# A change to a kernel

A Trainium2 kernel in raw Bass. Each change is traced through the code before it is run; then its result is given, and at the end why.

## The inputs

From the reference program:

~~~python
D_MODEL = 2048
BATCH = 1
SEQ = 256
DEPTH = 1
CONV_CH = 1024
CONV_K = 31
N_HEADS = 8
QK_NOPE = 128
QK_ROPE = 64
V_HEAD = 128
QK_HEAD = QK_NOPE + QK_ROPE
Q_LORA = 768
KV_LORA = 512
ATTN_CH = N_HEADS * V_HEAD
MIX_WIDTH = CONV_CH + ATTN_CH
IN_COLS = 2 * CONV_CH + Q_LORA + KV_LORA + QK_ROPE
ROPE_THETA = 10000.0
Q_BLOCK = 128
D_FF = ((8 * D_MODEL // 3 + 255) // 256) * 256
EPS = 1e-6
MIX_WIDTH_2 = D_MODEL
HEAD_DIM = 128
ATTN_WIDTH = MIX_WIDTH_2 // 2
ATTN_HEADS = ATTN_WIDTH // HEAD_DIM
KV_HEADS = 2
GQA_GROUP = ATTN_HEADS // KV_HEADS
WINDOW = 128
ATTN_BLOCK = 128
GLA_WIDTH = MIX_WIDTH_2 - ATTN_WIDTH
GLA_HEADS = 4
GLA_KEY_WIDTH = GLA_WIDTH // 2
GLA_DK = GLA_KEY_WIDTH // GLA_HEADS
GLA_DV = GLA_WIDTH // GLA_HEADS
GLA_DECAY_RANK = 16
GLA_GATE_NORMALIZER = 16.0
GLA_CHUNK = 64
D_FF_2 = 5632
CONV_WIDTH = 3
NORM_EPS = 1e-6
IN_TOTAL = sum(IN_WIDTHS)
_drawn_inputs = setup_inputs
def setup_inputs(seed=0):
    out = dict(first_inputs(seed))
    for name, value in second_inputs(seed + 1).items():
        if name != "x":
            out[name + "_2"] = value
    return out
def setup_inputs(seed=0):
    import zlib
    import numpy as np
    out = dict(_drawn_inputs(seed))
    spreads = {}
    factors = {'conv_ln_b': 3.958,
     'norm1_g_2': 5.277,
     'attn_q_norm_g_2': 8.0,
     'attn_k_norm_g_2': 8.0,
     'attn_sink_2': 8.0,
     'gla_ba_fwd_2': 7.547,
     'gla_ba_bwd_2': 7.451,
     'gla_out_norm_g_2': 8.0,
     'norm2_g_2': 5.915,
     'conv_b_2': 6.333}
    for name, (base, spread) in spreads.items():
        noise = np.random.default_rng([zlib.crc32(name.encode()), seed]).standard_normal(out[name].shape)
        drawn = base * np.exp(spread * noise) if base else spread * noise
        out[name] = __import__('jax').numpy.asarray(drawn.astype(out[name].dtype))
    for name, factor in factors.items():
        out[name] = (out[name] * factor).astype(out[name].dtype)
    return out
~~~

## The kernel

This version passes the check below. Parts that the changes do not touch are left out, as marked.

~~~python
from contextlib import ExitStack
import numpy as np
import concourse.bass as bass
from concourse import mybir
F32 = mybir.dt.float32
F32R = mybir.dt.float32r
I32 = mybir.dt.int32
ALU = mybir.AluOpType
ACT = mybir.ActivationFunctionType
X = mybir.AxisListType.X
P = 128
SEQ = 256
# ... lines 13 to 15 left out
NB = 512
EPS = 1e-6
RING = 4
# ... lines 19 to 33 left out
DFF = 5632
FC = DFF // P
FB = DFF // NB
# ... lines 37 to 39 left out
GH, DK, DV, RANK, CHUNK = 4, 128, 256, 16, 64
# ... lines 41 to 54 left out
SHAPES = []
def _phase(blocks, tiles, width):
    start = len(SHAPES)
    SHAPES.extend([(kc, width(b)) for b in range(blocks) for kc in tiles])
# ... lines 59 to 71 left out
T_FF1 = _phase(2 * FB, [2] * 8, lambda b: NB)
# ... lines 73 to 78 left out
T_FF2 = _phase(2 * FB, [2] * 8, lambda b: NB)
# ... lines 80 to 84 left out
SUM_AT = {(0, 6): 0, (0, 8): 1, (0, 11): 2, (0, 14): 3, (0, 16): 4,
          (1, 6): 5, (1, 8): 6, (1, 10): 7, (1, 13): 8, (1, 15): 9, (1, 18): 10, (2, 12): 11}
SUM_PAIRS = [7, 10, 13, 15, 17] + [7, 9, 12, 14, 16, 3, 18]
SUMS1 = len(SEVEN[0])
def seven_count(q, p):
    return sum(len(SEVEN[i]) for i in range(q)) + sum(i < p for i in SEVEN[q])
def sum_index(q, p):
    return SUM_PAIRS.index(p) if q == 0 else SUM_PAIRS.index(p, SUMS1)
def dn_tile(q, p, b):
# ... lines 94 to 99 stand in the diff
F_XT1, F_LAT, F_MIX1, F_XT2, F_FF1 = 0, 8, 13, 21, 29
F_XT3 = F_FF1
F_MIX2, F_XT4 = F_XT3 + 8, F_XT3 + 16
def tp_bank(F):
    return 4 + (F + (2 if F >= F_XT3 else 0)) % 4
GAINS = [("pre_mix_norm", KD), ("q_norm", QC), ("kv_norm", KVC), ("conv_b", CC), ("conv_ln_g", CC),
         ("conv_ln_b", CC), ("conv_out_norm", CC), ("attn_out_norm", CC), ("pre_ffn_norm", KD),
         ("norm1_g_2", KD), ("norm2_g_2", KD)]
# ... lines 108 to 113 left out
def build(nc, a, out):
    ctx = ExitStack()
    with ctx:
# ... lines 117 to 123 left out
        def sem(name):
            return ctx.enter_context(nc.semaphore(name))
# ... lines 126 to 130 left out
        raw = sb("raw", [P, RING, 2, NB])
        w_hi = sb("w_hi", [P, RING, 2, NB], F32R)
        w_lo = sb("w_lo", [P, RING, 2, NB], F32R)
# ... lines 134 to 202 left out
        prod_s = stage[:, 1].rearrange("p c s -> p (c s)").rearrange("p (t n) -> p t n", t=TOK)
        raw_s = gate_s
        prod_T = stage[:, 2]
        cg, cval = stage[:, 1], stage[:, 2]
        a_s = attn1[:, :, 0:NB]
        sg_s = attn1[:, :, NB:2 * NB]
        kpe = attn1[:, :, 0:3 * ROPE]
        pos = kpeT[:, 0, 0:TOK].bitcast(I32)
# ... lines 211 to 216 stand in the diff
            sem("params_landed"), sem("late_landed"), sem("grow_landed"), sem("out_landed"))
        rows_landed = sem("rows_landed")
        ident_ready, consts_ready, masks_ready = sem("ident_ready"), sem("consts_ready"), sem("masks_ready")
        rows_T, gains_ready = sem("rows_T"), sem("gains_ready")
        dve_step, act_step, pool_step = sem("dve_step"), sem("act_step"), sem("pool_step")
        ms_ready, rstd_ready, sq_done = sem("ms_ready"), sem("rstd_ready"), sem("sq_done")
        u_ready, cu_ready, cu_free = sem("u_ready"), sem("cu_ready"), sem("cu_free")
        conv_first, conv_tap = sem("conv_first"), sem("conv_tap")
        trig_arg, trig_abs, trig_done = sem("trig_arg"), sem("trig_abs"), sem("trig_done")
        at_T, at_qk, at_S, at_max, at_exp, at_PT, at_pT, at_PV, at_out = (
            sem("at_T"), sem("at_qk"), sem("at_S"), sem("at_max"), sem("at_exp"), sem("at_PT"), sem("at_pT"),
            sem("at_PV"), sem("at_out"))
        rope_ready, kpe_ready = sem("rope_ready"), sem("kpe_ready")
        qpe_half, qpe_T, qpe_copied = sem("qpe_half"), sem("qpe_T"), sem("qpe_copied")
        ln_mm, ln_dve, ln_act = sem("ln_mm"), sem("ln_dve"), sem("ln_act")
        mix_conv, conv_hi, y_ready = sem("mix_conv"), sem("conv_hi"), sem("y_ready")
        conv_silu, ln_centre, ln_square = sem("conv_silu"), sem("ln_centre"), sem("ln_square")
        first_hi, first_chunk = sem("first_hi"), sem("first_chunk")
        first_half, row_sq0 = sem("first_half"), sem("row_sq0")
        row_sq, row_y, x_new = sem("row_sq"), sem("row_y"), sem("x_new")
        ct_center, ct_free, cg_silu, prod_ready, aT_hi_ready, aT_ready, conv2_step = (
            sem("ct_center"), sem("ct_free"), sem("cg_silu"), sem("prod_ready"),
            sem("aT_hi_ready"), sem("aT_ready"), sem("conv2_step"))
        gate_turned, value_turned = sem("gate_turned"), sem("value_turned")
        comb_ready, comb_hi, comb_split, comb_used = sem("comb_ready"), sem("comb_hi"), sem("comb_split"), sem("comb_used")
        sums_ready, sums_hi, sums_split = sem("sums_ready"), sem("sums_hi"), sem("sums_split")
        ff_sums_ready, ff_sums_hi, ff_sums_split = sem("ff_sums_ready"), sem("ff_sums_hi"), sem("ff_sums_split")
        ff_ready, ff_hi, ff_split, ff_used = sem("ff_ready"), sem("ff_hi"), sem("ff_split"), sem("ff_used")
        ff_copied, ff_step, ff_added, ff_value = sem("ff_copied"), sem("ff_step"), sem("ff_added"), sem("ff_value")
        first_copied, extra_free, extra_in = sem("first_copied"), sem("extra_free"), sem("extra_in")
        turned, turn_rounded, turn_split = sem("turned"), sem("turn_rounded"), sem("turn_split")
        gl_mm, gl_act, gl_dve = sem("gl_mm"), sem("gl_act"), sem("gl_dve")
        fac_diff, fac_exp, fac_ready = sem("fac_diff"), sem("fac_exp"), sem("fac_ready")
        g_AT, g_at, g_KT, g_kt, g_SS, g_st, g_O, g_o = (
            sem("g_AT"), sem("g_at"), sem("g_KT"), sem("g_kt"), sem("g_SS"), sem("g_st"), sem("g_O"), sem("g_o"))
        mix2_ready, gate2_ready = sem("mix2_ready"), sem("gate2_ready")
        qk_normed, at_sum, half_added = sem("qk_normed"), sem("at_sum"), sem("half_added")
# ... lines 254 to 260 left out
        def a_sum(k, i):
            hi, lo = sum_slot(k)
            return hi[:, i, :], lo[:, i, :]
# ... lines 264 to 271 left out
        w_in2, w_out2, w_up2, w_down2 = (chunks(a["w_in_2"]), chunks(a["w_out_2"]), chunks(a["w_up_2"]),
# ... lines 273 to 276 left out
        def cols(n, w=NB):
            return bass.ts(n, w)
        def in_sbuf(eng, B, base=0):
            eng.wait_ge(gemm_free[B % 2], base + B // 2 + 1)
# ... lines 281 to 294 left out
        def _(sp):
            x_in = a["x"][0].rearrange("(t p) n -> p t n", p=P)
            def gain_loads(lo, hi):
                n = sum(k for _, k in GAINS[1:lo])
                for name, k in GAINS[lo:hi]:
                    sp.dma_start(rows[n:n + k, 0, :], a[name].rearrange("o (c p) -> (o c) p", p=P)).then_inc(params_landed, 16)
                    n += k
            def conv_loads():
                taps = a["conv_w"][0].rearrange("k (c p) -> (k c) p", p=P)
                sp.dma_start(rows[:, 1, :], taps[0:P, :]).then_inc(params_landed, 16)
                sp.dma_start(rows[0:TAPS * CC - P, 2, :], taps[P:TAPS * CC, :]).then_inc(params_landed, 16)
# ... lines 306 to 308 left out
                sp.dma_start(rows[0:2 * FC, 6, :], a["conv_b_2"].rearrange("o (c p) -> (o c) p", p=P)).then_inc(params_landed, 16)
            def other_loads():
                sp.dma_start(invf[:], a["inv_freq"].to_broadcast([P, 96])).then_inc(params_landed, 16)
                sp.dma_start(pos, a["positions"].rearrange("o (t p) -> p (o t)", p=P),
                             allow_slow_non_contiguous=True).then_inc(params_landed, 16)
                sp.dma_start(sinkb[:], a["attn_sink_2"].to_broadcast([P, HEADS])).then_inc(params_landed, 16)
            def load(c0, step, w, k0, at):
                kc, width = SHAPES[c0]
                s = c0 % RING
                if c0 >= RING:
                    sp.wait_ge(lo_ready, c0 - RING + 1 + step)
                sp.dma_start(raw[:, s, :kc, :width], w[:, k0:k0 + kc, at]).then_inc(raw_landed[s], 16)
            def load_block(c0, step, w, tiles, at):
                k0 = 0
                for n, kc in enumerate(tiles):
                    load(c0 + n, step, w, k0, at)
                    k0 += kc
            def load_gate(b, n):
                c0 = T_IN1 + 8 * b + n
                s = c0 % RING
                if c0 >= RING:
                    sp.wait_ge(lo_ready, c0 - RING + 1)
                for i in range(2):
                    at = i * CONV + b * GW
                    sp.dma_start(raw[:, s, :, cols(i, GW)], w_in[:, 2 * n:2 * n + 2, at:at + GW]).then_inc(raw_landed[s], 16)
            for n in range(2):
                sp.dma_start(x_sb[:, :, cols(n, GW)], x_in[:, :, cols(n, GW)]).then_inc(x_landed[n], 16)
                load_gate(0, n)
            for n in range(1, 4):
                sp.dma_start(x_sb[:, :, cols(n)], x_in[:, :, cols(n)]).then_inc(x_landed[n + 1], 16)
# ... lines 339 to 351 left out
            for b in range(3):
                load_block(T_IN1 + 8 * (GATES + b), 0, w_in, [2] * 8, slice(2 * CONV + b * LATW, 2 * CONV + (b + 1) * LATW))
            for b in range(3):
                load_block(T_UQ + 3 * b, 0, w_uq, [2] * 3, cols(b))
            for b in range(4):
                load_block(T_UKV + 2 * b, 0, w_ukv, [2] * 2, cols(b))
            for g, (n, i) in enumerate(OUT1_TILES):
                load(T_OUT1 + g, 0, w_out, CC * (1 - g // 16) + 2 * i, cols(n))
                if g == 9:
                    sp.wait_ge(at_T, HEADS)
                    sp.dma_start(grow_out[:], a["post_mix_norm"].to_broadcast([P, DM])).then_inc(grow_landed, 16)
            def ff1(j):
                load_block(T_FF1, 16 * j, w_gate, [2] * 8, cols(j))
                load_block(T_FF1 + 8, 16 * j, w_up, [2] * 8, cols(j))
            ff1(0)
            with sp.Fori(1, FF1_LAST + 1) as j:
                load_block(T_FF1, 16 * j, w_gate, [2] * 8, cols(j))
                for n in range(8):
                    load(T_FF1 + 8 + n, 16 * j, w_up, 2 * ((n + 7) % 8), cols(j))
            with sp.Fori(FF1_LAST + 1, FB) as j:
                ff1(j)
            def group_loads(q, w, n0):
                for p, b in dn_order():
                    load(dn_tile(q, p, b), 0, w, 2 * p, cols(n0 + b))
            group_loads(0, w_down, 0)
            for n in range(2):
                load_block(T_DN1B + 24 * n, 0, w_down, DN_TILES, cols(2 + n))
            for b, n in enumerate(B2_ORDER):
                load_block(T_IN2 + 8 * b, 0, w_in2, [2] * 8, slice(n * W2, (n + 1) * W2))
                if b == 0:
                    sp.wait_ge(row_y, 8)
                    for i, name in enumerate(("attn_q_norm_g_2", "attn_k_norm_g_2")):
                        sp.dma_start(gqk[:, i, :], a[name].to_broadcast([P, HD])).then_inc(late_landed, 16)
                    sp.dma_start(gla_g[:], a["gla_out_norm_g_2"].to_broadcast([P, DV])).then_inc(late_landed, 16)
                    for d, name in enumerate(("fwd", "bwd")):
                        sp.dma_start(wa2[0:RANK, d, :], a[f"gla_wa2_{name}_2"][0]).then_inc(late_landed, 16)
                        sp.dma_start(wa2[RANK:RANK + 1, d, :], a[f"gla_ba_{name}_2"]).then_inc(late_landed, 16)
            for g in range(16):
                load(T_OUT2 + g, 0, w_out2, CC + 2 * (g % 4), cols(g // 4))
            for g, (b, i) in enumerate(OUT2_TILES):
                load(T_OUT2 + 16 + g, 0, w_out2, 2 * PAIR_ORDER[i], cols(b))
            for n in range(8):
# ... lines 394 to 401 stand in the diff
                sp.wait_ge(row_y, 9 + n)
                sp.dma_start(out[0, :, cols(n)].rearrange("(t p) n -> p t n", p=P), x_sb[:, :, cols(n)])\
                  .then_inc(out_landed, 16)
            sp.wait_ge(row_y, 11)
            sp.dma_start(out[0, 0:P, 2 * NB:], x_sb[:, 0, 2 * NB:]).then_inc(out_landed, 16)
            for n in range(2, 4):
                sp.wait_ge(row_y, 10 + n)
                sp.dma_start(out[0, P:2 * P, cols(n)], x_sb[:, 1, cols(n)]).then_inc(out_landed, 16)
            sp.wait_ge(out_landed, 16 * 5)
        R = {}
# ... lines 412 to 419 left out
        def r_of(tensor, name, lo=0, n=None):
            at, k = R[name]
            return tensor[:, at + lo:at + lo + (k - lo if n is None else n)]
        @block.gpsimd
        def _(pool):
# ... lines 425 to 437 left out
            for d, (m, c) in enumerate([(-1, 1), (1, -1)]):
# ... lines 439 to 449 left out
            def rotate(part):
# ... lines 451 to 463 left out
                pool.tensor_tensor(x1, r3, r2, ALU.subtract)
                pool.tensor_tensor(x2, r4, r1, ALU.add).then_inc(rope_ready, 1)
                pool.wait_ge(rope_ready, part + 2)
            pool.wait_ge(consts_ready, 2)
            for n, name in enumerate(R_ORDER):
                pool.wait_ge(ms_ready, n + 1)
                k = R[name][1]
                pool.tensor_tensor(r_of(rstd, name), r_of(ms, name), minus_half[:, 0:k],
                                   ALU.pow).then_inc(rstd_ready, 1)
                if name in ("k", "qa"):
                    rotate([q[0] for q in QK_PARTS].index(name))
# ... lines 475 to 480 stand in the diff
                kc, width = SHAPES[c0]
                s = c0 % RING
                pe.wait_ge(lo_ready, c0 + 1 + step)
                for k in range(kc):
                    if k == 1 and second:
                        second()
                    for t in range(TOK):
                        o = banks(t, width)
                        first, last = start and k == 0, stop and k == kc - 1
                        xh, xl = A[0][:, k0 + k, t * P:(t + 1) * P], A[1][:, k0 + k, t * P:(t + 1) * P]
                        wh, wl = w_hi[:, s, k, :width], w_lo[:, s, k, :width]
                        pe.matmul(o, xh, wh, start=first, stop=False)
                        pe.matmul(o, xh, wl, start=False, stop=False)
                        mm = pe.matmul(o, xl, wh, start=False, stop=last)
                mm.then_inc(tile_used, 1)
            def gemm_by_half(c0, step, A, k0, kcs, banks, start):
                for t in range(TOK):
                    k = k0
                    for n, kc in enumerate(kcs):
                        s = (c0 + n) % RING
                        if t == 0:
                            pe.wait_ge(lo_ready, c0 + n + 1 + step)
                        for i in range(kc):
                            o = banks(t, NB)
                            first, last = start and n == 0 and i == 0, n == len(kcs) - 1 and i == kc - 1
                            xh, xl = A[0][:, k, t * P:(t + 1) * P], A[1][:, k, t * P:(t + 1) * P]
                            wh, wl = w_hi[:, s, i, :], w_lo[:, s, i, :]
# ... lines 508 to 515 left out
            def pair(p):
                return lambda t, width: ps[:, 2 * p + t, :width]
            H = (hT_hi, hT_lo)
# ... lines 519 to 526 left out
            def with_fills(c0, F, src, ready, banks):
# ... lines 528 to 530 left out
                for n in range(8):
                    if n == 0:
                        pe.wait_ge(first_chunk, 1 if F == F_XT2 else 2)
                        gemm_tile(c0, 0, H, 0, banks, True, False, lambda: pe.wait_ge(tp_free, F + 1))
# ... lines 535 to 583 left out
            def in1_tiles(lo, hi):
                for g in range(lo, hi):
                    b, n = divmod(g, 8)
                    if n == 0 and b >= 2:
                        pe.wait_ge(gemm_free[b % 2], b // 2)
# ... lines 589 to 601 left out
            def up_tiles(lo, hi):
                for g in range(lo, hi):
                    b, n = divmod(g, 3)
                    B = 7 + b
                    if n == 0:
                        pe.wait_ge(gemm_free[B % 2], B // 2)
# ... lines 608 to 668 left out
            def ukv_tile(g):
                b, n = divmod(g, 2)
                B = 10 + b
                if n == 0:
                    pe.wait_ge(gemm_free[B % 2], B // 2)
                pe.wait_ge(tp_free, F_LAT + 4 + n)
                gemm_tile(T_UKV + g, 0, L, QC + 2 * n, pair(B % 2), n == 0, n == 1)
            def out1_tile(g):
                n, i = OUT1_TILES[g]
                half = g // 16
                if i == 0 and half == 0:
                    pe.wait_ge(gemm_free[n % 2], 7 + n // 2)
                if i == 0 and half == 1 and n < 2:
                    pe.wait_ge(gemm_free[n], 9)
# ... lines 683 to 754 left out
            def ff_tiles(c0, step, p, lo, hi):
                for n in range(lo, hi):
                    gemm_tile(c0 + n, step, H, 2 * n, pair(p), n == 0, n == 7)
# ... lines 758 to 764 left out
            def ff_seven(j):
# ... lines 766 to 771 left out
                pe.wait_ge(lo_ready, c + 1 + step)
                three(ps[:, 4, :], a11, b11, True, True)
                three(ps[:, 0, :], a12, b21, False, True).then_inc(tile_used, 1)
                pe.wait_ge(gemm_free[1], G_FF1 + j)
                pe.wait_ge(lo_ready, c + 2 + step)
# ... lines 777 to 783 left out
            def ff_value_tile(n, j):
                c = T_FF1 + 8 + n
                pe.wait_ge(lo_ready, c + 1 + 16 * j)
# ... lines 787 to 793 left out
            with pe.Fori(1, FF1_LAST + 1) as j:
                pe.wait_ge(gemm_free[0], G_FF1 + j)
# ... lines 796 to 800 left out
            with pe.Fori(FF1_LAST + 1, FB) as j:
                pe.wait_ge(gemm_free[0], G_FF1 + j)
                ff_tiles(T_FF1, 16 * j, 0, 0, 8)
                pe.wait_ge(gemm_free[1], G_FF1 + j)
                ff_tiles(T_FF1 + 8, 16 * j, 1, 0, 8)
            A = (aT_hi, aT_lo)
            pe.wait_ge(gemm_free[0], G_FF1 + FB)
# ... lines 808 to 815 left out
            def dn_seven(q, p):
# ... lines 817 to 819 left out
                pe.wait_ge(lo_ready, ca + 1)
                three(dn_extra(q, 0), a_half(p, 0, 0), in_ring(ca, 0), first, last)
                three(dn_bank(q, 0, 0), a_half(p, 1, 0), in_ring(ca, 1), False, False).then_inc(tile_used, 1)
                pe.wait_ge(lo_ready, cb + 1)
# ... lines 824 to 836 left out
            for p, b in dn_order():
                if (p, b) == (0, 1):
                    pe.wait_ge(gemm_free[1], G_FF1 + FB)
                if (p, b) == (DN_PAIRS - 2, 0):
                    pe.wait_ge(turn_split, FB)
# ... lines 842 to 850 left out
            def in2_tiles(lo, hi):
                for g in range(lo, hi):
                    b, n = divmod(g, 8)
                    if n == 0:
                        pe.wait_ge(gemm_free[b % 2], G_IN2 + b // 2)
# ... lines 856 to 1034 left out
            pe.wait_ge(gemm_free[0], G_FF2)
            for g in range(32):
# ... lines 1037 to 1049 left out
                if g < 16:
# ... lines 1051 to 1054 left out
                    if i == 0 and b == 1:
                        pe.wait_ge(gemm_free[1], G_FF2)
# ... lines 1057 to 1066 left out
                        else:
                            pe.wait_ge(x_new, 16 + b + 1)
                if 27 <= g < 31:
                    x4_fill(g - 27)
                gemm_tile(T_OUT2 + g, 0, H, k0, pair(b % 2), i == 0, i == 3)
            for n in range(8):
                pe.wait_ge(tp_free, F_XT4 + n + 1)
                gemm_tile(T_FF2 + n, 0, H, 2 * XT4_ORDER[n], pair(0), n == 0, n == 7)
                if n < 4:
# ... lines 1076 to 1085 stand in the diff
                    for b in range(2):
                        for p in range(DN_PAIRS - 2, DN_PAIRS):
                            c = dn_tile(2, p, b)
                            if t == 0:
                                pe.wait_ge(lo_ready, c + 1)
                            three(dn_bank(2, t, b), a_half(p, 0, t), in_ring(c, 0), False, False)
                            mm = three(dn_bank(2, t, b), a_half(p, 1, t), in_ring(c, 1), False, p == DN_PAIRS - 1)
                            if t == 1:
                                mm.then_inc(tile_used, 1)
                        if t == 0:
                            mm.then_inc(first_half, 1)
            for q in (1, 2):
                for p, b in dn_order():
                    if q == 1 and (p, b) == (0, 1):
                        pe.wait_ge(gemm_free[1], G_FF2 + FB)
                    if q == 1 and (p, b) == (DN_PAIRS - 2, 0):
                        pe.wait_ge(aT_ready, FB)
# ... lines 1103 to 1110 left out
        def _(act):
            done = [0]
            def split_hi(c0, step):
                kc, width = SHAPES[c0]
                s = c0 % RING
                act.wait_ge(raw_landed[s], landed(c0, step))
                if c0 >= RING:
                    act.wait_ge(tile_used, c0 - RING + 1 + step)
                act.activation(w_hi[:, s, :kc, :width], raw[:, s, :kc, :width], ACT.Copy).then_inc(hi_ready, 1)
            def hi_upto(n):
                for g in range(done[0], n):
                    split_hi(g, 0)
                done[0] = max(done[0], n)
            def hi_tiles(c0, step, lo, hi):
                for g in range(c0 + lo, c0 + hi):
                    split_hi(g, step)
# ... lines 1127 to 1131 left out
            def fill_hi(F, dst, k, gain=None, apart=False):
                act.wait_ge(tp_ready, F + 1)
                b = tp_bank(F)
                for i in range(2):
# ... lines 1136 to 1138 left out
                    ins = act.activation(dst[:, k + i, :], ps[:, b, i * SEQ:(i + 1) * SEQ], ACT.Copy,
                                         **({"scale": gains[:, at:at + 1]} if gain else {}))
# ... lines 1141 to 1147 left out
            act.activation(gains[:, 0:KD], ps[:, 0, 0:KD], ACT.Copy).then_inc(gains_ready, 1)
            act.wait_ge(gains_ready, 1)
            for n in range(8):
                fill_hi(F_XT1 + n, hT_hi, 2 * n, ("pre_mix_norm", 2 * n))
                if n == 7:
                    act.wait_ge(rows_T, 2)
                    act.activation(gains[:, KD:G_ROWS], ps[:, 2, NB - G_ROWS + KD:NB], ACT.Copy)
                    act.activation(convw[:], ps[:, 2, 0:TAPS * CC], ACT.Copy).then_inc(gains_ready, 1)
                    act.wait_ge(rows_T, 3)
                    act.activation(conv2[:].rearrange("p k c -> p (k c)"), ps[:, 3, 0:8 * FC], ACT.Copy).then_inc(gains_ready, 1)
# ... lines 1158 to 1167 left out
            def scaled(B, gend, dst, name, at, width, func=ACT.Copy, free=True):
# ... lines 1169 to 1171 left out
                ins.then_inc(gemm_free[B % 2], 1)
            def gate_evac(b):
# ... lines 1174 to 1179 left out
                for t in range(TOK):
                    ins = act.activation(sg_s[:, t, at:at + GW], ps[:, 2 * (b % 2) + t, GW:2 * GW], ACT.Sigmoid,
                                         scale=r_of(rstd, "x0", t, 1))
                ins.then_inc(gemm_free[b % 2], 1)
            def cu_evac(b):
                act.wait_ge(cu_ready, b + 1)
                act.activation(uT[:, 2 * b:2 * b + 2, TAPS - 1:], ps[:, 6 + b % 2, :].rearrange("p (c s) -> p c s", c=2),
                               ACT.Copy).then_inc(cu_free, 1)
# ... lines 1188 to 1205 left out
            def z1_block(b):
                act.wait_ge(tile_used, T_IN1 + 8 * (b + 5))
                for t in range(TOK):
                    ins = act.activation(z1[:, t, b * 448:(b + 1) * 448], ps[:, 2 * (b % 2) + t, :448], ACT.Copy,
                                         scale=r_of(rstd, "x0", t, 1))
                ins.then_inc(gemm_free[b % 2], 1)
# ... lines 1212 to 1233 left out
            def attn1_qk(h):
# ... lines 1235 to 1237 left out
                act.activation(qkT[:, h % 2].rearrange("p i s -> p (i s)"), ps[:, 4, :], ACT.Copy).then_inc(at_qk, 1)
# ... lines 1239 to 1246 left out
            def attn1_pT(h):
# ... lines 1248 to 1250 left out
                act.activation(att1_p[:, h % 2, :], ps[:, 6, 0:3 * P], ACT.Copy).then_inc(at_pT, 1)
            def attn1_out(h):
                act.wait_ge(at_PV, h + 1)
                act.wait_ge(at_sum, h + 1)
                for t in range(TOK):
                    ins = act.activation(attn1[:, t, h * VD:(h + 1) * VD], ps[:, 7, t * P:(t + 1) * P], ACT.Copy,
                                         scale=asum[:, h % 2, 1, t:t + 1])
# ... lines 1258 to 1263 left out
            def qpe_copy(half, bank):
                act.wait_ge(qpe_T, half + 1)
                act.activation(qpeT[:, 2 * half:2 * half + 2, :].rearrange("p k s -> p (k s)"), ps[:, bank, :],
                               ACT.Copy).then_inc(qpe_copied, 1)
# ... lines 1268 to 1271 left out
            for s in range(SLOTS):
                if 0 <= s - 1 < HEADS:
                    attn1_qk(s - 1)
                if s == 0:
                    act.wait_ge(kpe_ready, 2)
                    act.activation(kpeT[:].rearrange("p e s -> p (e s)"), ps[:, 5, :], ACT.Copy).then_inc(kpe_ready, 1)
# ... lines 1278 to 1383 left out
            def silu1(j):
# ... lines 1385 to 1387 left out
                ins.then_inc(gemm_free[0], 1)
            def turn_hi(j):
                act.wait_ge(turned, j + 1)
                act.activation(aT_hi_flat[:, bass.ts(j, 4 * SEQ)], prod_T.rearrange("p c s -> p (c s)"),
                               ACT.Copy).then_inc(turn_rounded, 1)
# ... lines 1393 to 1397 left out
            act.activation(ff_s_hi[:], ff_sums[:], ACT.Copy).then_inc(ff_sums_hi, 1)
            with act.Fori(1, FF1_LAST + 1) as j:
                hi_tiles(T_FF1, 16 * j, 0, 8)
                c = T_FF1 + 8
                act.wait_ge(raw_landed[c % RING], landed(c, 16 * j))
                act.wait_ge(tile_used, c - RING + 1 + 16 * j)
                act.activation(w_hi[:, c % RING, 1, :], raw[:, c % RING, 1, :], ACT.Copy).then_inc(hi_ready, 1)
                turn_hi(j - 1)
                for i in range(2):
                    act.wait_ge(ff_ready, 2 * j - 1 + i)
                    act.activation(ff_comb_hi[:, 2 * i:2 * i + 2, :], ff_comb[:, 2 * i:2 * i + 2, :], ACT.Copy).then_inc(ff_hi, 1)
                hi_tiles(T_FF1, 16 * j, 9, 13)
                act.wait_ge(ff_used, j)
                act.activation(ff_comb[:, 0, :], ps[:, 4, :], ACT.Copy).then_inc(ff_copied, 1)
                hi_tiles(T_FF1, 16 * j, 13, 15)
                act.wait_ge(gemm_free[1], G_FF1 + j)
# ... lines 1414 to 1416 left out
            with act.Fori(FF1_LAST + 1, FB) as j:
# ... lines 1418 to 1420 left out
                act.wait_ge(gemm_free[1], G_FF1 + j)
# ... lines 1422 to 1427 left out
            def second_chunk_hi(c):
                s = c % RING
                act.wait_ge(raw_landed[s], landed(c, 0))
                act.wait_ge(tile_used, c - RING + 1)
                act.activation(w_hi[:, s, 1, :], raw[:, s, 1, :], ACT.Copy).then_inc(hi_ready, 1)
            def sums_round(k):
# ... lines 1434 to 1436 left out
                act.activation(sum_slot(k)[0], sum_work(k)[1][:], ACT.Copy).then_inc(sums_hi, 1)
            def comb_round(n):
                for i in range(2):
                    act.wait_ge(comb_ready, 2 * n + i + 1)
                    act.activation(w_comb_hi[:, 2 * i:2 * i + 2, :], w_comb[:, 2 * i:2 * i + 2, :], ACT.Copy).then_inc(comb_hi, 1)
            def group_hi(q):
                for p, b in dn_order():
# ... lines 1444 to 1454 left out
                    if (p, b) == (SEVEN[q][-1] + 3, 0):
                        act.wait_ge(comb_used, 2 * seven_count(q, p))
                        act.activation(w_comb[:, 0, :], dn_extra(q, 0), ACT.Copy).then_inc(first_copied, 1)
# ... lines 1458 to 1475 left out
            def z2_block(p):
                n = B2_ORDER[p]
                act.wait_ge(tile_used, T_IN2 + 8 * (p + 1))
                for t in range(TOK):
                    ins = act.activation(z2[:, t, n * W2:(n + 1) * W2], ps[:, 2 * (p % 2) + t, :W2], ACT.Copy,
                                         scale=r_of(rstd, "x2", t, 1))
                ins.then_inc(gemm_free[p % 2], 1)
# ... lines 1483 to 1488 left out
            act.activation(lrT[0:RANK].rearrange("p d s -> p (d s)"), ps[0:RANK, 4, :], ACT.Copy).then_inc(gl_act, 1)
# ... lines 1490 to 1516 left out
            for d in range(2):
# ... lines 1518 to 1524 left out
                act.activation(fac[:, d, 3], fac[:, d, 3], ACT.Exp, scale=-S16).then_inc(fac_exp, 1)
# ... lines 1526 to 1530 left out
            for i in range(2):
                act.activation(qT2[:, 2 * i:2 * i + 2, :], ps[:, 4 + i, :].rearrange("p (h s) -> p h s", h=2), ACT.Copy,
                               scale=float(DK) ** -0.5)
# ... lines 1534 to 1550 left out
            def k_copy(h):
# ... lines 1552 to 1554 left out
                act.activation(ktok[:].rearrange("p d t k -> p (d t k)"), ps[:, 5, :], ACT.Copy).then_inc(g_kt, 1)
# ... lines 1556 to 1565 left out
            def split_copy(F, pair_at, bank, after=None):
# ... lines 1567 to 1569 left out
                act.activation(hT_hi[:, 2 * pair_at:2 * pair_at + 2, :], ps[:, bank, :].rearrange("p (c s) -> p c s", c=2),
                               ACT.Copy).then_inc(tp_hi, 1)
            for g in range(43, 80):
# ... lines 1573 to 1583 left out
                if g == 76:
                    act.wait_ge(kpe_ready, 4)
                    act.activation(kaT[:].rearrange("p g s -> p (g s)"), ps[:, 6, :], ACT.Copy).then_inc(kpe_ready, 1)
# ... lines 1587 to 1590 left out
            for g in range(32):
# ... lines 1592 to 1596 left out
                if g % 4 == 2 and g // 4 < 4:
# ... lines 1598 to 1601 left out
                    act.activation(att2_q[:, p % 2].rearrange("p k s -> p (k s)"), ps[:, 4, :], ACT.Copy).then_inc(at_qk, 1)
# ... lines 1603 to 1605 left out
                if g % 2 == 1:
                    i = (g - 5) // 2
                    if 0 <= i < HEADS:
# ... lines 1609 to 1611 left out
                        act.activation(att2_p[:, i % 2].rearrange("p k s -> p (k s)"), ps[:, 6, :], ACT.Copy).then_inc(at_pT, 1)
# ... lines 1613 to 1616 left out
                    if 0 <= i < HEADS:
# ... lines 1618 to 1623 left out
                        for t in range(TOK):
                            ins = act.activation(att2_s[:, e, t, :], ps[:, 5, t * SEQ:(t + 1) * SEQ], ACT.Exp,
                                                 bias=amax[:, e, t, 2:3], scale=float(HD) ** -0.5,
# ... lines 1627 to 1629 left out
                if g % 2 == 0 and 0 <= i < HEADS:
# ... lines 1631 to 1633 left out
                    for t in range(TOK):
                        ins = act.activation(z2[:, t, h * HD:(h + 1) * HD],
                                             ps[:, 7, e * SEQ + t * HD:e * SEQ + (t + 1) * HD], ACT.Copy,
                                             scale=asum[:, e, 1, t:t + 1])
# ... lines 1638 to 1640 left out
                hi_upto(min(T_OUT2 + g + 2, T_FF2))
            for n in range(3, 8):
                if n >= 4:
                    act.wait_ge(tile_used, T_FF2)
                fill_hi(F_XT4 + n, hT_hi, 2 * XT4_ORDER[n], ("norm2_g_2", 2 * XT4_ORDER[n]))
                hi_upto(T_FF2 + n + 1)
            x_squares(20, lambda t: y_out[:, t * DM:(t + 1) * DM], "x3", T_FF2)
            act.wait_ge(rstd_ready, r_count("x3"))
            def copy2(j, half):
                act.wait_ge(tile_used, T_FF2 + 8 + 8 * half + 16 * j)
                for t in range(TOK):
                    ins = act.activation(raw_s[:, t, :], ps[:, 2 * half + t, :], ACT.Copy, scale=r_of(rstd, "x3", t, 1))
                ins.then_inc(gemm_free[half], 1)
            def center2(j, half, val=val_T):
                act.wait_ge(value_turned if half else gate_turned, j + 1)
                dst = cg if half == 0 else cval
                for c in range(4):
                    k = 4 * j + c + FC * half
                    src = val[:, c, :] if half else gate_T[:, c, :]
                    ins = act.activation(dst[:, c, :], src, ACT.Identity, scale=conv2[:, 1, bass.ts(k, 1)], bias=conv2[:, 3, bass.ts(k, 1)])
                    if c % 2:
                        ins.then_inc(ct_center, 1)
            def silu2(j):
                act.wait_ge(ct_free, 2 * j + 1)
                act.activation(cg[:], cg[:], ACT.Silu).then_inc(cg_silu, 1)
            def hidden_hi(j):
                act.wait_ge(prod_ready, j + 1)
                act.activation(aT_hi_flat[:, bass.ts(j, 4 * SEQ)], cg[:].rearrange("p c s -> p (c s)"), ACT.Copy)\
                   .then_inc(aT_hi_ready, 1)
# ... lines 1670 to 1688 stand in the diff
            hi_upto(T_DN2 + 3)
            copy2(FB - 1, 1)
            hi_upto(T_DN2 + 6)
            silu2(FB - 1)
            hi_upto(T_DN2 + 8)
            center2(FB - 1, 1, val_end)
            hi_upto(T_DN2 + 11)
            hidden_hi(FB - 1)
            hi_upto(T_DN2 + 12)
            for q in (1, 2):
                group_hi(q)
        @block.vector
        def _(dve):
            done = [0]
            count = [0]
            def split_lo(c0, step):
                kc, width = SHAPES[c0]
                s = c0 % RING
                dve.wait_ge(hi_ready, c0 + 1 + step)
                dve.tensor_tensor(w_lo[:, s, :kc, :width], raw[:, s, :kc, :width],
                                  w_hi[:, s, :kc, :width].bitcast(F32), ALU.subtract).then_inc(lo_ready, 1)
            def lo_upto(n):
                for g in range(done[0], n):
                    split_lo(g, 0)
                done[0] = max(done[0], n)
            def lo_tiles(c0, step, lo, hi):
                for g in range(c0 + lo, c0 + hi):
                    split_lo(g, step)
            def step(ins):
                count[0] += 1
                ins.then_inc(dve_step, 1)
                dve.wait_ge(dve_step, count[0])
            def fill_lo(F, hi, lo, k, gain=None, apart=0):
                b = tp_bank(F)
                for i in range(2):
# ... lines 1724 to 1730 left out
                    h = hi[:, k + i, :].bitcast(F32)
                    if gain:
                        at = G_AT[gain[0]] + gain[1] + i
                        ins = dve.scalar_tensor_tensor(out=lo[:, k + i, :], in0=src, scalar=gains[:, at:at + 1],
                                                       in1=h, op0=ALU.mult, op1=ALU.subtract)
                    else:
                        ins = dve.tensor_tensor(lo[:, k + i, :], src, h, ALU.subtract)
# ... lines 1738 to 1740 left out
            def mean_sq(name, width, src=None):
                dve.tensor_scalar(r_of(ms, name), r_of(ss, name) if src is None else src, 1.0 / width, EPS, ALU.mult,
# ... lines 1743 to 1747 left out
            def turn_strips(dst, src, lo, hi):
                for n in range(lo, hi):
# ... lines 1750 to 1760 left out
            def gate_u(b):
                in_sbuf(dve, b)
                u = a_s[:, :, cols(b % 2, GW)]
                dve.tensor_tensor(u, u, sg_s[:, :, cols(b % 2, GW)], ALU.mult).then_inc(u_ready, 1)
# ... lines 1765 to 1875 left out
            def attn1_lo(h):
                dve.wait_ge(tp_hi, F_MIX1 + h + 1)
                at = G_AT["attn_out_norm"] + h
                dve.scalar_tensor_tensor(out=hT_lo[:, CC + h, :], in0=ps[:, 7, SEQ:2 * SEQ], scalar=gains[:, at:at + 1],
                                         in1=hT_hi[:, CC + h, :].bitcast(F32), op0=ALU.mult,
                                         op1=ALU.subtract).then_inc(tp_free, 1)
# ... lines 1882 to 2024 left out
            def product(j):
                dve.wait_ge(gemm_free[0], G_FF1 + 1 + j)
# ... lines 2027 to 2030 left out
                ins.then_inc(gemm_free[1], 1)
            aT_hi_flat = aT_hi[:].rearrange("p c s -> p (c s)")
            aT_lo_flat = aT_lo[:].rearrange("p c s -> p (c s)")
            def turn_lo(j):
                dve.wait_ge(turn_rounded, j + 1)
                dve.tensor_tensor(aT_lo_flat[:, bass.ts(j, 4 * SEQ)], prod_T.rearrange("p c s -> p (c s)"),
                                  aT_hi_flat[:, bass.ts(j, 4 * SEQ)].bitcast(F32),
                                  ALU.subtract).then_inc(turn_split, 1)
            def ff_sums_all():
# ... lines 2040 to 2046 left out
                dve.tensor_tensor(s4, a12, s2, ALU.subtract).then_inc(ff_sums_ready, 1)
                dve.wait_ge(ff_sums_hi, 1)
                dve.tensor_tensor(ff_s_lo[:], ff_sums[:], ff_s_hi[:].bitcast(F32), ALU.subtract).then_inc(ff_sums_split, 1)
            def ff_combine(j):
# ... lines 2051 to 2056 left out
                dve.tensor_tensor(t3, raw[:, sb_, 1, :], raw[:, sb_, 0, :], ALU.subtract).then_inc(ff_ready, 1)
                dve.wait_ge(ff_ready, 2 * j - 1)
                dve.tensor_tensor(t2, raw[:, sb_, 1, :], t1, ALU.subtract).then_inc(ff_step, 1)
                dve.wait_ge(ff_step, 3 * j - 2)
                dve.tensor_tensor(t4, raw[:, sa, 1, :], t2, ALU.subtract).then_inc(ff_ready, 1)
            def ff_combine_rest(j):
                c = T_FF1 + 8
                dve.wait_ge(hi_ready, c + 1 + 16 * j)
                dve.tensor_tensor(w_lo[:, c % RING, 1, :], raw[:, c % RING, 1, :], w_hi[:, c % RING, 1, :].bitcast(F32),
                                  ALU.subtract).then_inc(lo_ready, 1)
                for i in range(2):
                    dve.wait_ge(ff_hi, 2 * j - 1 + i)
                    dve.tensor_tensor(ff_comb_lo[:, 2 * i:2 * i + 2, :], ff_comb[:, 2 * i:2 * i + 2, :],
                                      ff_comb_hi[:, 2 * i:2 * i + 2, :].bitcast(F32), ALU.subtract).then_inc(ff_split, 1)
# ... lines 2071 to 2089 left out
            def ff_turn(j, after, seven):
# ... lines 2091 to 2094 left out
                for n in range(4):
                    lo_tiles(T_FF1, 16 * j, 3 + n, 4 + n)
                    if n == 0:
                        dve.wait_ge(gemm_free[1], G_FF1 + j)
# ... lines 2099 to 2126 left out
            for n in range(4):
                lo_upto(T_DN1 + 4 + n)
                if n == 0:
                    dve.wait_ge(gemm_free[1], G_FF1 + FB)
# ... lines 2131 to 2134 left out
            def second_chunk_lo(c):
                s = c % RING
                dve.wait_ge(hi_ready, c + 1)
                dve.tensor_tensor(w_lo[:, s, 1, :], raw[:, s, 1, :], w_hi[:, s, 1, :].bitcast(F32),
                                  ALU.subtract).then_inc(lo_ready, 1)
            def sums(k):
# ... lines 2141 to 2149 left out
                dve.tensor_tensor(s4, a12, s2, ALU.subtract).then_inc(sums_ready, 1)
            def sums_rest(k):
                dve.wait_ge(sums_hi, k + 1)
                hi, lo = sum_slot(k)
                dve.tensor_tensor(lo, sum_work(k)[1][:], hi.bitcast(F32), ALU.subtract).then_inc(sums_split, 1)
            def combine(q, p):
                n = seven_count(q, p)
                sa, sb_ = dn_tile(q, p, 0) % RING, dn_tile(q, p, 1) % RING
                for b in range(2):
                    c = dn_tile(q, p, b)
                    dve.wait_ge(raw_landed[c % RING], landed(c, 0))
# ... lines 2161 to 2164 left out
                dve.tensor_tensor(t3, raw[:, sb_, 1, :], raw[:, sb_, 0, :], ALU.subtract).then_inc(comb_ready, 1)
# ... lines 2166 to 2169 left out
                dve.tensor_tensor(t4, raw[:, sa, 1, :], t2, ALU.subtract).then_inc(comb_ready, 1)
            def comb_rest(n):
                for i in range(2):
                    dve.wait_ge(comb_hi, 2 * n + i + 1)
                    dve.tensor_tensor(w_comb_lo[:, 2 * i:2 * i + 2, :], w_comb[:, 2 * i:2 * i + 2, :],
                                      w_comb_hi[:, 2 * i:2 * i + 2, :].bitcast(F32), ALU.subtract).then_inc(comb_split, 1)
# ... lines 2176 to 2368 left out
            def split_rest(F, pair_at, bank):
                dve.wait_ge(tp_hi, F + 1)
                dve.tensor_tensor(hT_lo[:, 2 * pair_at:2 * pair_at + 2, :], ps[:, bank, :].rearrange("p (c s) -> p c s", c=2),
                                  hT_hi[:, 2 * pair_at:2 * pair_at + 2, :].bitcast(F32), ALU.subtract).then_inc(tp_free, 1)
# ... lines 2373 to 2377 left out
            for g in range(32):
# ... lines 2379 to 2417 left out
                lo_upto(min(T_OUT2 + g + 2, T_FF2))
            fill_lo(F_XT4 + 3, hT_hi, hT_lo, 2 * XT4_ORDER[3], ("norm2_g_2", 2 * XT4_ORDER[3]))
            lo_upto(T_FF2 + 1)
            half_add(T_OUT2 + 32, 1, x_new)
            for n in range(4, 8):
                lo_upto(T_FF2 + n - 1)
                fill_lo(F_XT4 + n, hT_hi, hT_lo, 2 * XT4_ORDER[n], ("norm2_g_2", 2 * XT4_ORDER[n]))
            lo_upto(T_FF2 + 10)
            dve.wait_ge(sq_done, 11)
            mean_sq("x3", DM)
            lo_upto(T_FF2 + 12)
            dve.wait_ge(gemm_free[0], G_FF2 + 1)
            for n in range(4):
                lo_upto(T_FF2 + 13 + n)
                ins = turn_strips(gate_T[:], raw_s, 4 * n, 4 * n + 4)
            ins.then_inc(gate_turned, 1)
            def value_strips(j, dst, n):
                if n == 0:
                    dve.wait_ge(gemm_free[1], G_FF2 + 1 + j)
# ... lines 2437 to 2456 left out
                                                       scalar=conv2[:, 2, bass.ts(k, 1)], in1=dst[:, c, 0:SEQ - 1],
                                                       op0=ALU.mult, op1=ALU.add)
                ins.then_inc(ct_free, 1)
            def product2(j):
                dve.wait_ge(cg_silu, j + 1)
                dve.wait_ge(ct_free, 2 * j + 2)
                dve.tensor_tensor(cg[:], cg[:], cval[:], ALU.mult).then_inc(prod_ready, 1)
            def hidden_lo(j):
# ... lines 2465 to 2481 stand in the diff
                dve.wait_ge(ct_free, 2 * j)
                for n in range(4):
                    lo_tiles(T_FF2, 16 * j, 12 + n, 13 + n)
                    ins = turn_strips(gate_T[:], raw_s, 4 * n, 4 * n + 4)
                ins.then_inc(gate_turned, 1)
            done[0] = T_DN2
            lo_upto(T_DN2 + 2)
            taps2(FB - 1, 0)
            for n in range(4):
                lo_upto(T_DN2 + 4 + n)
                value_strips(FB - 1, val_end, n)
            lo_upto(T_DN2 + 8)
            taps2(FB - 1, 1, val_end)
            product2(FB - 1)
            lo_upto(T_DN2 + 12)
            hidden_lo(FB - 1)
            def half_row(q, t, b):
                x = x_sb[:, t, cols(2 * q - 2 + b)]
# ... lines 2500 to 2535 left out
~~~

## The check

Each version is built for the chip and then run in the instruction-level simulator with its race detector on. The run must end, and the outputs must be finite and agree with the reference within bounds. A version can fail by a data race, a semaphore race, a deadlock, NaN or inf, wrong values, a read of memory that it has not written, or a refusal by the build. The simulator fills memory that was never written with NaN and refuses most reads of bytes that still belong to an earlier tile.

## Change 1, to the kernel above

~~~diff
--- before.py
+++ after.py
@@ -94,6 +94,7 @@
     return DN_GROUP[q] + (2 * b + p if p < 2 else 2 * p + b)
 def dn_order():
     return [(0, 0), (1, 0), (0, 1), (1, 1)] + [(p, b) for p in range(2, DN_PAIRS) for b in range(2)]
+ADDED = [4, 6, 9, 11]
 G_FF1 = 9
 G_IN2 = G_FF1 + FB
 G_FF2 = G_IN2 + 5
@@ -211,6 +212,8 @@
         raw_landed = [sem(f"raw_landed{s}") for s in range(RING)]
         hi_ready, lo_ready, tile_used = sem("hi_ready"), sem("lo_ready"), sem("tile_used")
         gemm_free = [sem("gemm_free0"), sem("gemm_free1")]
+        negated, pool_seen, sp_seen = sem("negated"), sem("pool_seen"), sem("sp_seen")
+        lo_added = [sem(f"lo_added{s}") for s in range(RING)]
         tp_ready, tp_hi, tp_free = sem("tp_ready"), sem("tp_hi"), sem("tp_free")
         x_landed = [sem(f"x_landed{n}") for n in range(5)]
         params_landed, late_landed, grow_landed, out_landed = (
@@ -394,8 +397,11 @@
                 load(T_FF2 + n, 0, w_up2, 2 * XT4_ORDER[n], cols(0))
             load_block(T_FF2 + 8, 0, w_up2, [2] * 8, cols(FB))
             with sp.Fori(1, FB) as j:
-                load_block(T_FF2, 16 * j, w_up2, [2] * 8, cols(j))
-                load_block(T_FF2 + 8, 16 * j, w_up2, [2] * 8, cols(j + FB))
+                for n in range(16):
+                    if n - RING in ADDED:
+                        sp.wait_ge(lo_added[n % RING], 16 * j)
+                        sp.sem_inc(sp_seen)
+                    load(T_FF2 + n, 16 * j, w_up2, 2 * (n % 8), cols(j + FB * (n // 8)))
             for q in (1, 2):
                 group_loads(q, w_down2, 2 * q - 2)
             for n in range(2):
@@ -475,6 +481,11 @@
                 if name == "qc":
                     rotate(2)
                     rotate(3)
+            with pool.Fori(1, FB) as j:
+                for i, n in enumerate(ADDED):
+                    pool.wait_ge(negated, 4 * j - 3 + i)
+                    pool.sem_inc(pool_seen)
+                    pool.dma_start(w_lo[:, n % RING], raw[:, n % RING], accum_op=ALU.add).then_inc(lo_added[n % RING], 16)
         @block.tensor
         def _(pe):
             def gemm_tile(c0, step, A, k0, banks, start, stop, second=None):
@@ -1076,10 +1087,12 @@
                     x4_fill(n + 4)
             ff_tiles(T_FF2 + 8, 0, 1, 0, 8)
             with pe.Fori(1, FB) as j:
-                pe.wait_ge(gemm_free[0], G_FF2 + j)
-                ff_tiles(T_FF2, 16 * j, 0, 0, 8)
-                pe.wait_ge(gemm_free[1], G_FF2 + j)
-                ff_tiles(T_FF2 + 8, 16 * j, 1, 0, 8)
+                for half in range(2):
+                    pe.wait_ge(gemm_free[half], G_FF2 + j)
+                    for n in range(8 * half, 8 * half + 8):
+                        if n in ADDED:
+                            pe.wait_ge(lo_added[n % RING], 16 * j)
+                        gemm_tile(T_FF2 + n, 16 * j, H, 2 * (n % 8), pair(half), n % 8 == 0, n % 8 == 7)
             pe.wait_ge(gemm_free[0], G_FF2 + FB)
             def dn2_last():
                 for t in range(TOK):
@@ -1670,19 +1683,24 @@
             hi_upto(T_FF2 + 11)
             copy2(0, 0)
             hi_upto(T_FF2 + 16)
+            def up2_hi(j, lo, hi):
+                for n in range(lo, hi):
+                    split_hi(T_FF2 + n, 16 * j)
+                    if n in ADDED:
+                        act.activation(w_lo[:, n % RING], raw[:, n % RING], ACT.Copy, scale=-1.0).then_inc(negated, 1)
             with act.Fori(1, FB) as j:
-                hi_tiles(T_FF2, 16 * j, 0, 2)
+                up2_hi(j, 0, 2)
                 center2(j - 1, 0)
-                hi_tiles(T_FF2, 16 * j, 2, 3)
+                up2_hi(j, 2, 3)
                 copy2(j - 1, 1)
-                hi_tiles(T_FF2, 16 * j, 3, 6)
+                up2_hi(j, 3, 6)
                 silu2(j - 1)
-                hi_tiles(T_FF2, 16 * j, 6, 8)
+                up2_hi(j, 6, 8)
                 center2(j - 1, 1)
-                hi_tiles(T_FF2, 16 * j, 8, 11)
+                up2_hi(j, 8, 11)
                 copy2(j, 0)
                 hidden_hi(j - 1)
-                hi_tiles(T_FF2, 16 * j, 11, 16)
+                up2_hi(j, 11, 16)
             done[0] = T_DN2
             hi_upto(T_DN2 + 2)
             center2(FB - 1, 0)
@@ -2465,17 +2483,23 @@
                 dve.wait_ge(aT_hi_ready, j + 1)
                 dve.tensor_tensor(aT_lo_flat[:, bass.ts(j, 4 * SEQ)], cg[:].rearrange("p c s -> p (c s)"),
                                   aT_hi_flat[:, bass.ts(j, 4 * SEQ)].bitcast(F32), ALU.subtract).then_inc(aT_ready, 1)
+            def up2_lo(j, lo, hi):
+                for n in range(lo, hi):
+                    if n in ADDED:
+                        dve.engine_nop().then_inc(lo_ready, 1)
+                    else:
+                        split_lo(T_FF2 + n, 16 * j)
             with dve.Fori(1, FB) as j:
-                lo_tiles(T_FF2, 16 * j, 0, 2)
+                up2_lo(j, 0, 2)
                 taps2(j - 1, 0)
-                lo_tiles(T_FF2, 16 * j, 2, 3)
+                up2_lo(j, 2, 3)
                 for n in range(4):
-                    lo_tiles(T_FF2, 16 * j, 3 + n, 4 + n)
+                    up2_lo(j, 3 + n, 4 + n)
                     value_strips(j - 1, val_T, n)
-                lo_tiles(T_FF2, 16 * j, 7, 8)
+                up2_lo(j, 7, 8)
                 taps2(j - 1, 1)
                 product2(j - 1)
-                lo_tiles(T_FF2, 16 * j, 8, 12)
+                up2_lo(j, 8, 12)
                 hidden_lo(j - 1)
                 dve.wait_ge(gemm_free[0], G_FF2 + 1 + j)
                 dve.wait_ge(aT_ready, j)
~~~

### Trace

1. The diff, hunk by hunk.
 - `ADDED = [4, 6, 9, 11]`: tile offsets within one trip of the second FF-up phase.
 - Semaphores: `negated`, `pool_seen`, `sp_seen`, and `lo_added[0..3]`.
 - SP loop: 16 loads per trip. At n = 8, 10, 13, 15 it adds `wait_ge(lo_added[n % RING], 16 * j)` and an increment of `sp_seen`.
 - Pool loop, j = 1..10: waits on `negated`, then an accumulating DMA `w_lo[:, n % RING] += raw[:, n % RING]`, with `lo_added[n % RING]` +16.
 - PE loop: the same tiles and banks, plus a wait on `lo_added` for added tiles.
 - ACT loop: after `split_hi` of an added tile, writes `w_lo[:, n % RING]` from `raw[:, n % RING]` with scale -1.0 and increments `negated`.
 - DVE loop: `engine_nop` increments `lo_ready` in place of `split_lo` for added tiles.

2. Intended arithmetic. ACT's F32R output is the rounded value of -raw, which is -w_hi. Adding raw gives raw - w_hi, the same value as `split_lo`. The DMA is issued from Pool, and the Trainium skill's DMA page ties both accumulate and cast (an F32 source to a float32r destination always casts) to SWDGE. The engine choice is therefore right. Whether the cast is applied before or after the add is not stated by the skill. If it came before, the low part would be lost. This stays open and is secondary to what follows.

3. Counts of the new semaphores. `negated` gains 4 per trip. Pool waits 4j-3+i: at j=1 for 1, 2, 3, 4, at j=5 for 17..20, at j=10 for 37..40, and ACT supplies 40 in all. Offsets 4, 6, 9, 11 have n % 4 = 0, 2, 1, 3, so each `lo_added` gets one DMA per trip and reads 16j after trip j. SP at n=8 uses index 0 (n=4), at n=10 index 2 (n=6), at n=13 index 1 (n=9), at n=15 index 3 (n=11). PE uses the same indices. No two DMAs on one `lo_added` are in flight together, because SP waits for the earlier trip before later loads. These counts close.

4. Is there a cycle? SP at n=8 waits for Pool's DMA for n=4. Pool waits for ACT's `negated`, which follows `split_hi` of n=4. That needs `raw_landed` and `tile_used` of n=0 only. PE reaches n=0 without n=4. No cycle appears; the DVE nop has no wait.

5. Which ring slot does tile n occupy? `split_hi`, `split_lo`, `load` and `gemm_tile` all use `s = c0 % RING`, with c0 = T_FF2 + n. The new lines use `n % RING`. The two agree only if T_FF2 is a multiple of 4, so T_FF2 has to be formed.

6. Tile numbers are positions in `SHAPES`, and `_phase` starts at `len(SHAPES)` with no padding before `extend`. The first load is `load_gate(0, 0)`, tile T_IN1, and ACT's `done` starts at 0, so T_IN1 = 0. The printed loads then run:
 - in1: 8 * (GATES + 3), a multiple of 8 (56 with four gate blocks).
 - uq: 3 blocks of 3 = 9.
 - ukv: 4 blocks of 2 = 8.
 - out1: two halves of 16 = 32.
 - ff1: 16 * 11 = 176.
 - dn1 group 0: 2 * 22 = 44.
 - dn1b: two blocks with stride 24 = 48.
 - in2: 8 per block, 10 blocks (`G_FF2 = G_IN2 + 5`, loop to 80) = 80.
 - out2: 32, also seen in `half_add(T_OUT2 + 32, ...)`.
 The sum is 56+9+8+32+176+44+48+80+32 = 485. Every term but the 9 is a multiple of 4, so T_FF2 mod 4 = 1 even if the block counts of in1 or in2 differed. The `_phase` calls for most of these are left out, but the sequential `hi_upto` needs tile numbers without holes, which the printed loads fix.

7. The step 16j is a multiple of 4, so the offset of one holds on every trip. Tile n=4 is c=489, slot 1; n=6 is slot 3; n=9 is slot 2; n=11 is slot 0. The new lines touch slots 0, 2, 1, 3. Each is the slot of tile n-1: 488 is in slot 0, 490 in slot 2, 493 in slot 1, 495 in slot 3.

8. First trip, j=1, n=4 by hand. ACT runs `split_hi` for c = 489 + 16 into w_hi slot 1, then writes w_lo slot 0 while reading raw slot 0. Slot 0 belongs to tile n=3. DVE's `split_lo(T_FF2 + 3, 16)` writes `w_lo[:, 0]` after `hi_ready` for n=3. ACT waits before its write for `raw_landed[1]` and for `tile_used` of n=0. Neither says that DVE has written w_lo slot 0 for n=3, nor that PE has finished reading it. In the other direction, DVE waits for `hi_ready` of n=3, which ACT passed before the negation. So two writes of `w_lo[:, 0]`, by ACT and DVE, have no order.

9. Could DVE's program order help? DVE waits for nothing on `negated`. For n=4 it only issues `dve.engine_nop().then_inc(lo_ready, 1)`. PE for n=3 waits for `lo_ready` and then reads w_lo slot 0, with no wait on `lo_added` because 3 is not in `ADDED`. ACT's negation and Pool's accumulate can both fall under PE's reads. The conflict stays.

10. raw slot 0 is also exposed. SP's load of n=7 (c=492, slot 0) waits only for `lo_ready` up to n=3. The lo_added wait comes at n=8. So a DMA may write raw slot 0 while ACT or Pool's accumulate reads it, which is a second unordered pair.

11. Values. Tile n=4's own w_lo slot 1 is written by nobody in the trip, so PE would use the low part left from n=0, and w_lo slot 0 is disturbed for n=3. That is wrong data too, but the low parts are small against the weights, and the race is met at the access itself.

12. Remaining places. PE banks, `gemm_free` waits and `H` indices `2 * (n % 8)` match the former calls. SP columns `j + FB * (n // 8)` match cols(j) and cols(j + FB). ACT's and DVE's ranges still cover 0..16. The Pool loop comes after its rotations, with nothing printed following it there.

13. Weighing. The slot mismatch gives, on the first trip, ACT and DVE writes to `w_lo[:, 0]` and PE reads of it with no ordering wait. The missing order exists on every schedule, so a race detector should report it before the outputs are compared. Wrong values rank second, and a refusal of the casting accumulate third. The forecast is a data race.

Verdict before the run: it fails with a data race (chance of passing: 8 in 100).

### Result

The version failed with a data race.

~~~text
RaceCondition: Single-core race (core 0)
WRITE(w_lo) without proper synchronization with prior op WRITE(w_lo) which is DVE instruction #1581, but this WRITE is only synchronized with DVE instructions through #1570.
Prior Instruction I-13955 : DVE TensorTensor wait:S[hi_ready]>=R[DVE_tmp_13952] out=[dt.float32r@w_lo_set:[[4096, 128], [1, 1024]]] in=[dt.float32@raw_set:[[4096, 128], [1, 1024]], dt.float32@w_hi_set:[[4096, 128], [1, 1024]]] op=AluOpType.subtract  update:S[lo_ready]++1
Current Instruction I-10900 : ACT Activation out=[dt.float32r@w_lo_set:[[4096, 128], [1, 1024]]] in=[dt.float32@raw_set:[[4096, 128], [1, 1024]], 0, -1, 0] func=ActivationFunctionType.Copy  update:S[negated]++1
~~~

## Trying a fix

Step 8 of the trace finds this fault. The current write is ACT's negation (`scale=-1.0`, `negated`); the prior is DVE's `split_lo` subtraction (`lo_ready`), instruction #1581, while ACT is synchronized only through #1570. Both data paths, ACT's and Pool's, need slot `(T_FF2 + n) % RING`.

~~~diff
--- before.py
+++ after.py
@@ -486,5 +486,6 @@
                     pool.wait_ge(negated, 4 * j - 3 + i)
                     pool.sem_inc(pool_seen)
-                    pool.dma_start(w_lo[:, n % RING], raw[:, n % RING], accum_op=ALU.add).then_inc(lo_added[n % RING], 16)
+                    s = (T_FF2 + n) % RING
+                    pool.dma_start(w_lo[:, s], raw[:, s], accum_op=ALU.add).then_inc(lo_added[n % RING], 16)
         @block.tensor
         def _(pe):
@@ -1688,5 +1689,6 @@
                     split_hi(T_FF2 + n, 16 * j)
                     if n in ADDED:
-                        act.activation(w_lo[:, n % RING], raw[:, n % RING], ACT.Copy, scale=-1.0).then_inc(negated, 1)
+                        s = (T_FF2 + n) % RING
+                        act.activation(w_lo[:, s], raw[:, s], ACT.Copy, scale=-1.0).then_inc(negated, 1)
             with act.Fori(1, FB) as j:
                 up2_hi(j, 0, 2)
~~~

`split_hi` waits for `tile_used` of tile n-4, so ACT's negation of the same slot follows the last DVE write and PE read. The `lo_added` waits protect PE and the load of tile n+4. Semaphore indices already agree by tile offset, so their counts stand. The main remaining risk is the accumulating DMA into float32r: a cast before the add could lose the low part and give wrong values. Passing is still the likelier outcome. Chance of passing: 72 in 100.

The patched version passed the check.

The pass confirms that both data paths on the tile's own slot are ordered, and that the cast and add gave values within bounds in the simulator; the patched version was not run on a chip. The patch cures the fault with no added wait, and gives up no part of the change. `lo_added` keeps its offset index, which is sound because loader, Pool and PE agree on it. No other printed place needs mending.

## Why change 1 failed

A ring slot goes with the tile number: `split_hi`, `split_lo`, `load` and `gemm_tile` all take `s = c0 % RING`. Before the change only `split_lo` wrote w_lo in this loop, after `hi_ready`, which carries ACT's `tile_used` wait for the same slot. With `n % RING` the negation of n = 4 lands in the slot of n = 3, and no wait of ACT covers the `split_lo` of n = 3. A chip would be harmed: the Trainium skill's overview says that engines synchronize only through semaphores, and even in a lucky order n = 4 gets no low part of its own.

The trace in hindsight. Steps 5 to 8 decided it: T_FF2 was formed as 485, the slots compared, and ACT's waits listed; the sum and the slots recount correctly.

Step 11 is false where it says "Tile n=4's own w_lo slot 1 is written by nobody in the trip". `split_lo` writes slot 1 for n = 0, 8 and 12, and the misplaced negation and DMA of n = 9 land there too. What holds is that nothing writes n = 4's low part before PE uses it.

On the doubt in step 2 the pass shows that the build accepts the accumulating DMA and that the simulator's outputs stay within bounds. It does not show whether the cast or the add comes first, and no run on a chip was made. Step 10's second race, a load into raw slot 0 under ACT or Pool reads, is absent from the patched version: n = 8's load refills n = 4's slot after `lo_added`. Step 6 inferred unprinted `_phase` calls from printed loads. The patch changes only the slot, so its pass bears out that `T_FF2` is not a multiple of `RING`; the value 485 itself stays inferred.

To carry over. When a change indexes a shared ring by an offset within a phase, work out the phase's base tile number modulo the ring size and compare the slot with the one the existing helpers use for that tile.
